# A change to a kernel

A Trainium2 kernel in Tile. Each change is traced through the code before it is run; then its result is given, and at the end why.

## The inputs

From the reference program:

~~~python
D_MODEL = 1024
BATCH = 1
SEQ = 512
DEPTH = 2
CHUNK = 64
N_A_LAYERS = DEPTH // 2
N_B_LAYERS = DEPTH - N_A_LAYERS
A_WIDTH = 2 * D_MODEL
A_GROUP_LEN = 128
A_HEAD_CH = 128
A_HEADS = A_WIDTH // A_HEAD_CH
B_HEAD_DIM = 64
B_HEADS = D_MODEL // B_HEAD_DIM
B_WIDTH = B_HEADS * B_HEAD_DIM
B_PREV_CHUNKS = 8
B_BAND = (B_PREV_CHUNKS + 1) * CHUNK
B_LEFT_PAD = B_PREV_CHUNKS * CHUNK
REL_CLIP = 256
N_REL = 2 * REL_CLIP + 1
EPS = 1e-6
NEG_INF = -1e30
DEPTH_2 = 1
HG_HEADS = 8
HG_DIM = 128
HG_WIDTH = HG_HEADS * HG_DIM
HG_CHUNK = 32
MLA_HEADS = 8
QK_NOPE = 128
QK_ROPE = 64
QK_DIM = QK_NOPE + QK_ROPE
V_DIM = 128
Q_LORA = 3 * D_MODEL // 8
KV_LORA = D_MODEL // 4
MLA_WIDTH = MLA_HEADS * V_DIM
Q_BLOCK = 128
ROPE_THETA = 10000.0
N_BRANCH = 2
IN_SPLITS = (HG_WIDTH, HG_WIDTH, HG_WIDTH, HG_WIDTH,
             Q_LORA, KV_LORA, QK_ROPE, MLA_WIDTH,
             N_BRANCH * D_MODEL)
IN_COLS = sum(IN_SPLITS)
_drawn_inputs = setup_inputs
def setup_inputs(seed=0):
    out = dict(first_inputs(seed))
    for name, value in second_inputs(seed + 1).items():
        if name != "x":
            out[name + "_2"] = value
    return out
def setup_inputs(seed=0):
    import zlib
    import numpy as np
    out = dict(_drawn_inputs(seed))
    spreads = {}
    factors = {'a_norm_g': 3.305,
     'a_ln_g': 8.0,
     'a_ln_b': 8.0,
     'kv_norm_g': 8.0,
     'b_norm_g': 8.0,
     'final_norm_g': 2.71,
     'norm_g_2': 5.962,
     'b_gate_2': 8.0,
     'lb_logits_2': 8.0,
     'hg_norm_g_2': 28.646,
     'q_a_g_2': 8.0,
     'kv_a_g_2': 8.0,
     'final_norm_g_2': 7.745}
    for name, (base, spread) in spreads.items():
        noise = np.random.default_rng([zlib.crc32(name.encode()), seed]).standard_normal(out[name].shape)
        drawn = base * np.exp(spread * noise) if base else spread * noise
        out[name] = __import__('jax').numpy.asarray(drawn.astype(out[name].dtype))
    for name, factor in factors.items():
        out[name] = (out[name] * factor).astype(out[name].dtype)
    return out
~~~

## The kernel

This version passes the check below. Parts that the changes do not touch are left out, as marked.

~~~python
from contextlib import ExitStack
import concourse.bass as bass
import concourse.tile as tile
from concourse import mybir
from concourse._compat import with_exitstack
F32 = mybir.dt.float32
F32R = mybir.dt.float32r
U32 = mybir.dt.uint32
ACTF = mybir.ActivationFunctionType
ALU = mybir.AluOpType
AX = mybir.AxisListType
S = 512
D = 1024
EPS = 1e-6
NEG = -1e30
GAIN_COLS = {"a": 0, "kv": 8, "b": 16, "f": 24, "n2": 32, "f2": 40, "bg": 48, "lb": 64, "hg": 80, "qa": 81, "kva": 84}
N_GAIN = 86
HANK = 639
FILL = [("cq", 0), ("cq", 1), ("cq", 2), ("ckv", 0), ("ckv", 1), ("kr", 0), ("g0", 0), ("g0", 1)]
def chunk_order():
    o = []
    o += [("av", g, j) for g in range(4) for j in range(4)]
    for h in range(9):
        o += [("au", h), ("az", h)]
    o += [("ao", 0, m) for m in range(8)]
    for h in range(9, 16):
        o += [("au", h), ("az", h)]
    o += [("ao", 1, m) for m in range(8)]
    o += [("bv", g, j) for g in range(2) for j in range(4)]
    o += [("bk", m) for m in range(8)]
    o += [("bq", g, j) for g in range(2) for j in range(4)]
    o += [("bz", m) for m in range(8)]
    o += [("bo", m) for m in range(8)]
    o += [("hi", g, j) for g in range(2) for j in range(4)]
    o += [("hz", g, j) for g in range(2) for j in range(4)]
    for h in range(8):
        o += [("hf", h), ("hq", h), FILL[h]]
    o += [("g0", m) for m in range(2, 8)]
    o += [("pa", m) for m in range(4)]
    o += [("vm", 0), ("vm", 1), ("qr", 0), ("qr", 1)]
    o += [("pa", m) for m in range(4, 8)]
    o += [("kn", 0), ("qn", 0), ("mz", 0), ("qn", 1), ("mz", 1), ("mz", 2)]
    o += [("kn", 1), ("qn", 2), ("mz", 3), ("mz", 4), ("qn", 3), ("mz", 5), ("mz", 6), ("mz", 7)]
    o += [("g1", m) for m in range(4)]
    for m in range(4):
        o += [("pb", m), ("g1", m + 4)]
    o += [("pb", m) for m in range(4, 8)]
    o += [("wo", g, j) for g in range(2) for j in range(4)]
    return o
ORDER = chunk_order()
WIDTH = {"qn": 768, "qr": 768}
@with_exitstack
def kernel_body(ctx: ExitStack, tc: tile.TileContext, wall, x_t, gains, ln_gb, ws_t, b_s, hank, c_mats,
                          c_scan, c_hgmask, c_causal, c_cos, c_sin, f2, out):
    nc = tc.nc
    ctx.enter_context(tc.manual_schedule())
    wp = ctx.enter_context(tc.tile_pool(name="wp", bufs=3))
    cp = ctx.enter_context(tc.tile_pool(name="cp", bufs=1))
    up = ctx.enter_context(tc.tile_pool(name="up", bufs=80))
    sp = ctx.enter_context(tc.tile_pool(name="sp", bufs=24))
    dp = ctx.enter_context(tc.tile_pool(name="dp", bufs=4))
    pp = ctx.enter_context(tc.tile_pool(name="pp", bufs=8, space=bass.MemoryType.PSUM))
    dr = ctx.enter_context(tc.tile_pool(name="dr", bufs=1, space=bass.MemoryType.DRAM))
    def U(dt=F32):
        return up.tile([128, S], dt, tag="u", name="u")
    fixed = {}
    def P(k=None):
        if k in fixed:
            return fixed[k]
        return pp.tile([128, S], F32, tag="p", name="p")
    def fix():
        fixed.update({k: P() for k in ("s0", "s1", "st", "t0", "t1", "av", "z0", "z1")})
    def Sm(n=4):
        return sp.tile([128, 16], F32, tag="s", name="s")[:, 0:n]
    def Dt():
        return dp.tile([128, 128], F32, tag="d", name="d")
    def mm(o, l, r, start, stop):
        nc.tensor.matmul(o, l, r, start=start, stop=stop)
    def tsl(t):
        return slice(t * 128, t * 128 + 128)
    act = nc.scalar.activation
    vec = nc.vector
    def tt(o, a, b, op):
        vec.tensor_tensor(o, a, b, op)
    def ts(o, a, s1, op0, s2=None, op1=None):
        if op1 is None:
            vec.tensor_scalar(o, a, s1, None, op0)
        else:
            vec.tensor_scalar(o, a, s1, s2, op0, op1)
    def stt(o, a, s, b, op0, op1):
        vec.scalar_tensor_tensor(o, a, s, b, op0, op1)
    def copy_a(o, a, scale=1.0):
        act(o, a, ACTF.Copy, scale=scale)
    def copy_v(o, a, scale=None):
        if scale is None:
            vec.tensor_copy(o, a)
        else:
            ts(o, a, scale, ALU.mult)
    bg = []
    def pump(n=1):
        for _ in range(n):
            if bg:
                bg.pop(0)()
    def drain():
        while bg:
            bg.pop(0)()
    class Weights:
        def __init__(self):
            self.i = 0
            self.nd = 0
            self.ns = 0
            self.raw = {}
            self.hl = {}
        def load(self):
            i = self.nd
            if i >= len(ORDER):
                return
            n = WIDTH.get(ORDER[i][0], 1024)
            r = wp.tile([128, 1024], F32, tag="raw", name="raw", bufs=3)
            if i == 0:
                nc.sync.dma_start(r[:, 0:512], wall[i, :, 0:512])
                nc.scalar.dma_start(r[:, 512:1024], wall[i, :, 512:1024])
            else:
# ... lines 124 to 126 left out
        def split(self, mid=None):
            i = self.ns
            if i >= len(ORDER):
                return
            while self.nd <= i:
                self.load()
            r, n = self.raw.pop(i)
            h = wp.tile([128, 1024], F32R, tag="wh", name="wh")
            l = wp.tile([128, 1024], F32R, tag="wl", name="wl")
            for a, b in ((0, 512), (512, 1024)) if i == 0 else ((0, n),):
                copy_a(h[:, a:b], r[:, a:b])
                tt(l[:, a:b], r[:, a:b], h[:, a:b], ALU.subtract)
                if mid is not None and a == 0:
                    mid()
            self.hl[i] = (h, l)
            self.ns += 1
        def next(self, key):
            i = self.i
            assert ORDER[i] == key, (i, ORDER[i], key)
            while self.ns <= i + 2 and self.ns < len(ORDER):
                self.split()
            while self.nd <= i + 4 and self.nd < len(ORDER):
                self.load()
            self.i += 1
            pump()
            return self.hl.pop(i)
    W = Weights()
    cm = cp.tile([128, 384], F32, name="cm")
    ident, flip, ones = cm[:, 0:128], cm[:, 128:256], cm[:, 256:384]
    gt = cp.tile([128, N_GAIN], F32, name="gt")
    mhalf = cp.tile([128, 16], F32, name="mhalf")
    def gain(name, m):
        c = GAIN_COLS[name] + m
        return gt[:, c:c + 1]
    nc.sync.dma_start(gt, gains)
    nc.gpsimd.memset(mhalf, -0.5)
    warm = U()
    vec.memset(warm, 0.0)
    copy_a(mhalf[:, 8:9], mhalf[:, 0:1])
    warm_ps = P()
    for _ in range(3):
        mm(warm_ps, warm[:, 0:128], warm, True, True)
    def fm_mm(ps, h, l, xs, w_of, kts, first, last):
        n = len(kts)
        for a, kt in enumerate(kts):
            mm(ps, w_of(h, kt), xs[kt][0], first and a == 0, False)
            mm(ps, w_of(l, kt), xs[kt][0], False, False)
        for a, kt in enumerate(kts):
            mm(ps, w_of(h, kt), xs[kt][1], False, last and a == n - 1)
    def w8(t, kt):
        return t[:, kt * 128:kt * 128 + 128]
    def fm(key, xs):
        h, l = W.next(key)
        ps = P()
        fm_mm(ps, h, l, xs, w8, range(8), True, True)
        return ps
    def fm_late(keys, xs, late=1, mid=None):
        hs = []
        pss = []
        for key in keys:
            h, l = W.next(key)
            ps = P()
            fm_mm(ps, h, l, xs, w8, range(8 - late), True, False)
            if mid is not None:
                mid()
                mid = None
            hs.append((h, l))
            pss.append(ps)
        for (h, l), ps in zip(hs, pss):
            fm_mm(ps, h, l, xs, w8, range(8 - late, 8), False, True)
        return pss
    def tm(name, g, xs, hooks=()):
        pss = [P() for _ in range(4)]
        for j in range(4):
            if j < len(hooks):
                hooks[j]()
            h, l = W.next((name, g, j))
            its = [(i, t) for i in range(2) for t in range(4)]
            if j == 3 and g:
                its = [(i, t) for t in range(4) for i in range(2)]
            for i, t in its:
                kt = 2 * j + i
                wh, wl = h[:, i * 512:i * 512 + 512], l[:, i * 512:i * 512 + 512]
                mm(pss[t], xs[kt][0][:, tsl(t)], wh, kt == 0, False)
                mm(pss[t], xs[kt][0][:, tsl(t)], wl, False, False)
                mm(pss[t], xs[kt][1][:, tsl(t)], wh, False, kt == 7)
        return pss
    class Stats:
        def __init__(self):
            self.acc = None
        def add(self, x, scale=1.0):
            sq = U()
            act(sq, x, ACTF.Square, scale=scale)
            if self.acc is None:
                self.acc = sq
            else:
                nc.gpsimd.tensor_tensor(self.acc, self.acc, sq, ALU.add)
        def add_all(self, xs):
            sq = [U() for _ in xs]
            for o, x in zip(sq, xs):
                act(o, x, ACTF.Square)
            for i in (1, 2, 3):
                nc.gpsimd.tensor_tensor(sq[0], sq[0], sq[i], ALU.add)
            for i in (5, 6, 7, 0):
                tt(sq[4], sq[4], sq[i], ALU.add)
            self.acc = sq[4]
        def cols(self):
            ps = P()
            for t in range(4):
                mm(ps[:, t:t + 1], self.acc[:, tsl(t)], ones[:, 0:1], True, True)
            self.acc = None
            return ps[:, 0:4]
    def rs_col(ms_src, n):
        ms, r = Sm(), Sm()
        ts(ms, ms_src, 1.0 / n, ALU.mult, EPS, ALU.add)
        nc.gpsimd.tensor_tensor(r, ms, mhalf[:, 0:4], ALU.pow)
        return r
    def bcast(rc):
        ps = P()
        for t in range(4):
            dg = Dt()
            ts(dg, ident, rc[:, t:t + 1], ALU.mult)
            mm(ps[:, tsl(t)], ones, dg, True, True)
        o = U()
        copy_a(o, ps)
        return o
    def split_scaled(x, g):
        h, l = U(F32R), U(F32R)
        copy_a(h, x, g)
        stt(l, x, g, h, ALU.mult, ALU.subtract)
        return h, l
    def split_plain(x):
        h, l = U(F32R), U(F32R)
        copy_a(h, x)
        tt(l, x, h, ALU.subtract)
        return h, l
    def normed(x, g, rbc):
        tmp = U()
        stt(tmp, x, g, rbc, ALU.mult, ALU.mult)
        return split_plain(tmp)
    def normed_bg(dst, xs, gs, rbc, per=1):
        tmps = {}
        hs = {}
        def step(i):
            if i < len(xs):
                tmps[i] = U()
                stt(tmps[i], xs[i], gs[i], rbc[0], ALU.mult, ALU.mult)
                hs[i] = U(F32R)
                copy_a(hs[i], tmps[i])
            if i > 0:
                l = U(F32R)
                tt(l, tmps.pop(i - 1), hs[i - 1], ALU.subtract)
                dst.append((hs[i - 1], l))
        n = len(xs) + 1
        for i0 in range(0, n, per):
            bg.append(lambda i0=i0: [step(i) for i in range(i0, min(n, i0 + per))])
    def norm_hooks(stats, box, pre=None):
        def h1():
            box["col"] = (pre or (lambda: rs_col(stats.cols(), D)))()
        def h2():
            box["bc"] = [bcast(box["col"])]
        return h1, h2
    X = []
    XS = []
# ... lines 291 to 298 left out
    def load_mix(i):
        b = U()
        nc.gpsimd.dma_start(b, bass.AP(b_s.tensor, b_s.offset + i * 512, [[0, 128], [1, 512]]))
        bs_t.append(b)
        w = U()
        nc.gpsimd.dma_start(w, ws_t[:, i * 512:i * 512 + 512])
        nc.gpsimd.memset(w.rearrange("p (h t) -> p h t", t=128)[64:128, :, 0:64], 0.0)
        ws_tiles.append(w)
# ... lines 307 to 315 left out
    V = [[None] * 4 for _ in range(4)]
    stats = [cp.tile([128, 24], F32, name=f"bn{t}") for t in range(4)]
    rbox = {}
    XN = []
    def nop():
        pass
    h1, h2 = norm_hooks(st, rbox)
    for g in range(4):
        pss = tm("av", g, XS, ((nop, nop, nop, h1), (nop, h2), (), ())[g])
# ... lines 325 to 343 left out
    def ln_group(g):
        gb, bb = U(), U()
        nc.gpsimd.dma_start(gb, bass.AP(ln_gb.tensor, ln_gb.offset + g * 512, [[0, 128], [1, 512]]))
        nc.gpsimd.dma_start(bb, bass.AP(ln_gb.tensor, ln_gb.offset + 2048 + g * 512, [[0, 128], [1, 512]]))
        def step(t):
            v = V[t][g]
            stt(v, v, mu[t][:, 0:1], gb, ALU.subtract, ALU.mult)
            stt(v, v, lrs[:, t:t + 1], bb, ALU.mult, ALU.add)
        for t in range(4):
            bg.append(lambda t=t: step(t))
    def gm_uz(h):
        ps = fm(("au", h), XN)
        u = U()
        act(u, ps, ACTF.Gelu_apprx_tanh)
        ps = fm(("az", h), XN)
        th, sz = U(), U()
        act(th, ps, ACTF.Tanh, scale=0.5)
        stt(sz, th, 1.0, ps, ALU.add, ALU.mult)
        return u, sz
    def gm_mix(h, u, sz):
        ps = P()
        g, o = h // 4, (h % 4) * 128
        for t in range(4):
            mm(ps[:, tsl(t)], V[t][g][:, o:o + 128], ws_tiles[g][:, o:o + 128], True, True)
        m = U()
        tt(m.rearrange("p (g t) -> p g t", t=128), ps.rearrange("p (g t) -> p g t", t=128),
           bs_t[g][:, o:o + 128].unsqueeze(1).broadcast_to((128, 4, 128)), ALU.add)
        stt(m, m, 0.5, u, ALU.mult, ALU.mult)
        tt(m, m, sz, ALU.mult)
        return split_plain(m)
    ln_group(0)
    pend = None
    Y = []
    X1 = [None] * 8
    for h in range(16):
        if h == 9:
# ... lines 380 to 383 left out
            Y = []
# ... lines 385 to 393 left out
    XK = []
    def a_fin(m, ps):
        tt(X[m], X[m], ps, ALU.add)
        XK.append(split_scaled(X[m], gain("kv", m)))
        stB.add(X[m])
    for m, ps in enumerate(fm_late([("ao", 1, 0), ("ao", 1, 1)], Y)):
        a_fin(m, ps)
    for m in range(2, 8):
        a_fin(m, fm(("ao", 1, m), Y))
    del Y, V
    VB = [[None] * 2 for _ in range(4)]
    XB = []
    for g in range(2):
        pss = tm("bv", g, XK, (nop,) + norm_hooks(stB, rbox) if g == 0 else ())
        if g == 0:
            r1 = rbox["col"]
            r1b = rbox["bc"][0]
            normed_bg(XB, X, [gain("b", kt) for kt in range(8)], [r1b])
        for t in range(4):
            v = U()
            copy_a(v, pss[t], r1[:, t:t + 1])
            VB[t][g] = v
    K = []
    for m in range(8):
        ps = fm(("bk", m), XK)
        k = U()
        tt(k, ps, r1b, ALU.mult)
        K.append(k)
    del XK
    def stack_hl(src, ro, eng):
        o = U(F32R)
        b = 64 - ro
        copy_a(o[ro:ro + 64, 128:512], src[ro:ro + 64, 128:512])
        eng.tensor_tensor(o[b:b + 64, 128:512], src[ro:ro + 64, 128:512], o[ro:ro + 64, 128:512], ALU.subtract)
        return o
    KD, KQ = {}, {}
    def b_dup(h):
        if h < 16:
            src = K[h // 2][64 * (h % 2):64 * (h % 2) + 64, :]
            kd = U()
            nc.sync.dma_start(kd[0:64, :], src)
            nc.sync.dma_start(kd[64:128, :], src)
            KD[h] = kd
    def q_stack(h):
        if h < 16:
            KQ[h] = (stack_hl(Q[h // 2], 64 * (h % 2), nc.gpsimd),) + KQ[h]
    def b_stack(h):
        if h < 16:
            kd = KD[h]
            kh, kl = U(F32R), U(F32R)
            copy_a(kh, kd)
            nc.gpsimd.tensor_tensor(kl, kd, kh, ALU.subtract)
            KQ[h] = kh, kl
    for h in range(3):
        b_dup(h)
    b_stack(0)
    b_stack(1)
    QT = [[None] * 2 for _ in range(4)]
    for g in range(2):
        pss = tm("bq", g, XB)
        for t in range(4):
            q = U()
            (copy_a if t % 2 else copy_v)(q, pss[t], 0.125)
            QT[t][g] = q
    def b_q(m):
        ps = P()
        for t in range(4):
            nc.tensor.transpose(ps[:, tsl(t)], QT[t][m // 4][:, (m % 4) * 128:(m % 4) * 128 + 128], flip)
        q = U()
        (copy_a if m % 2 else copy_v)(q, ps)
        return q
    Q = {}
    def softmax_max(get_in0, get_in1, scale):
        pr = [U(), U(), U()]
        def view(i):
            return (pr[1][:, 384:512], pr[2][:, 0:256], pr[1][:, 0:384], pr[0])[i]
        mx, nm, sm = Sm(), Sm(), Sm()
        for i in (3, 2, 0, 1):
            vec.tensor_tensor_reduce(view(i), get_in0(i), get_in1(i), 1.0, -3e38, ALU.add, ALU.max, mx[:, i:i + 1])
        ts(nm, mx, -scale, ALU.mult)
        return view, nm, sm
    def softmax_exp(view, nm, sm, scale):
        for i in (3, 2, 0, 1):
            act(view(i), view(i), ACTF.Exp, bias=nm[:, i:i + 1], scale=scale, accum_out=sm[:, i:i + 1])
    def softmax_norm(view, nm, sm):
        rs = Sm()
        vec.reciprocal(rs, sm)
        for i in (3, 2, 0, 1):
            ts(view(i), view(i), rs[:, i:i + 1], ALU.mult)
    def score_banks():
        b = [P("s0"), P("s1"), P("st")]
        return lambda i: (b[1][:, 384:512], b[2][:, 256:512], b[1][:, 0:384], b[0])[i]
    def transpose_probs(view, perm):
        b = [P("t0"), P("t1"), P("st")]
        spots = [b[0], b[1][:, 0:384], b[2][:, 0:256], b[1][:, 384:512]]
        for i in (3, 2, 0, 1):
            for kb in range(i + 1):
                nc.tensor.transpose(spots[kb][:, tsl(i - kb)], view(i)[:, tsl(kb)], perm)
        return b
    def evac_probs(b):
        o = [U(), U(), U()]
        copy_a(o[0], b[0])
        vec.tensor_copy(o[1], b[1])
        copy_a(o[2][:, 0:256], b[2][:, 0:256])
        return [o[0], o[1][:, 0:384], o[2][:, 0:256], o[1][:, 384:512]]
    def b_bias(h):
        hb = U()
        nc.sync.dma_start(hb, bass.AP(hank.tensor, hank.offset + h * HANK, [[1, 128], [1, 512]]))
        nc.gpsimd.memset(hb[64:128, 448:512], NEG)
        return hb
    bias_t = {0: b_bias(0), 1: b_bias(1)}
    def b_scores(h):
        m, ro = h // 2, 64 * (h % 2)
        sc = score_banks()
        kd, (qs, kh, kl) = KD.pop(h), KQ.pop(h)
        for i in (3, 2, 0, 1):
            n = 128 * (i + 1)
            if i:
                mm(sc(i), qs[:, tsl(i)], kh[:, 0:n], True, False)
                mm(sc(i), qs[:, tsl(i)], kl[:, 0:n], False, True)
            else:
                mm(sc(i), Q[m][ro:ro + 64, tsl(i)], kd[ro:ro + 64, 0:n], True, True)
        return sc
    def b_soft(h, sc):
        hb = bias_t.pop(h)
        if h + 2 < 16:
            bias_t[h + 2] = b_bias(h + 2)
        return softmax_max(sc, lambda i: hb[:, 384 - 128 * i:512], 1.0)
    def b_av(m, pts):
        ps = P("av")
        for kb in range(4):
            for hh in range(2):
                h = 2 * m + hh
                mm(ps[64 * hh:64 * hh + 64, kb * 128:512], VB[kb][h // 8][:, (h % 8) * 64:(h % 8) * 64 + 64],
                   pts[hh][kb], kb == 0, kb == 3)
        return ps
    def silu2(ps):
        th, sz = U(), U()
        act(th, ps, ACTF.Tanh, scale=0.5)
        stt(sz, th, 1.0, ps, ALU.add, ALU.mult)
        return sz
    def gated(ps, sz):
        y = U()
        stt(y, ps, 0.5, sz, ALU.mult, ALU.mult)
        h, l = U(F32R), U(F32R)
        copy_a(h, y)
        nc.gpsimd.tensor_tensor(l, y, h, ALU.subtract)
        return h, l
    YB = []
    SZ = {}
    PT = {}
    zst = {}
    def z_half(h):
        m = h // 2
        wh, wl, ps = zst[m]
        kts = range(4 * (h % 2), 4 * (h % 2) + 4)
        fm_mm(ps, wh, wl, XB, w8, kts, h % 2 == 0, h % 2 == 1)
    Q[0] = b_q(0)
    q_stack(0)
    q_stack(1)
    for m in range(1, 8):
        Q[m] = b_q(m)
    fix()
    zst[0] = W.next(("bz", 0)) + (P("z0"),)
    z_half(0)
    prev = b_soft(0, b_scores(0))
    softmax_exp(*prev, 1.0)
    softmax_norm(*prev)
    for h in range(16):
        cur = prev
        more, m, mp = h + 1 < 16, h // 2, h // 2 - 1
        av = h % 2 == 0 and h >= 2
        if h:
            z_half(h)
        b_stack(h + 2)
        if more:
            nsc = b_scores(h + 1)
        tb = transpose_probs(cur[0], flip)
        b_dup(h + 3)
        if more:
            prev = b_soft(h + 1, nsc)
        if h % 2:
            SZ[m] = silu2(zst.pop(m)[2])
        if av:
            avp = b_av(mp, (PT.pop(h - 2), PT.pop(h - 1)))
        if h % 2 and more:
            zst[m + 1] = W.next(("bz", m + 1)) + (P(("z0", "z1")[(m + 1) % 2]),)
        q_stack(h + 2)
        PT[h] = evac_probs(tb)
        if more:
            softmax_exp(*prev, 1.0)
        if av:
            YB.append(gated(avp, SZ.pop(mp)))
        if more:
            softmax_norm(*prev)
    fixed.clear()
    gn = Sm(8)
    tt(gn, gt[:, 24:32], gt[:, 32:40], ALU.mult)
    st1, st2 = Stats(), Stats()
    XO = []
    def b_fin(m, ps):
        tt(X[m], X[m], ps, ALU.add)
        XO.append(split_scaled(X[m], gn[:, m:m + 1]))
        st1.add(X[m])
        st2.add(X[m], gain("f", m))
    def last_pair():
        YB.append(gated(b_av(7, (PT.pop(14), PT.pop(15))), SZ.pop(7)))
    for m, ps in enumerate(fm_late([("bo", 0), ("bo", 1)], YB, mid=last_pair)):
        b_fin(m, ps)
    del XB, K, Q, QT, VB
    for m in range(2, 8):
        b_fin(m, fm(("bo", m), YB))
    del YB
    def res_scales():
        r3 = rs_col(st1.cols(), D)
        ms2 = st2.cols()
        a, b = Sm(), Sm()
        tt(a, r3, r3, ALU.mult)
        tt(b, a, ms2, ALU.mult)
        r4 = rs_col(b, D)
        rr = Sm()
        tt(rr, r3, r4, ALU.mult)
        rbox["r3"] = r3
        return rr
    VH = [[None] * 2 for _ in range(4)]
    XN = []
    x3d = dr.tile([128, 4, 1024], F32, name="x3d")
    for g in range(2):
        def h3():
            rbox["r3b"] = [bcast(rbox["r3"])]
        pss = tm("hi", g, XO, (nop,) + norm_hooks(None, rbox, res_scales) + (h3,) if g == 0 else ())
        if g == 0:
            rr = rbox["col"]
            normed_bg(XN, X, [gn[:, kt:kt + 1] for kt in range(8)], rbox["bc"], 3)
        for t in range(4):
            v = U()
            copy_a(v, pss[t], rr[:, t:t + 1])
            VH[t][g] = v
    del XO
    def spill(t):
        o = [U(), U()]
        for g in range(2):
            ps = P()
            for i in range(4):
                nc.tensor.transpose(ps[:, tsl(i)], X3[4 * g + i][:, tsl(t)], ident)
            copy_a(o[g], ps)
            nc.gpsimd.dma_start(x3d[:, t, g * 512:g * 512 + 512], o[g])
        if t == 3:
            X3.clear()
    def make_x3(i):
        for kt in (2 * i, 2 * i + 1):
            x3 = U()
            stt(x3, X[kt], gain("f", kt), rbox["r3b"][0], ALU.mult, ALU.mult)
            X3.append(x3)
    X3 = []
    for i in range(4):
        bg.append(lambda i=i: make_x3(i))
    for t in range(4):
        bg.append(lambda t=t: spill(t))
    lbw = [Sm(8) for _ in range(4)]
    mx8, l0, l1 = Sm(8), gt[:, 64:72], gt[:, 72:80]
    tt(mx8, l0, l1, ALU.max)
    tt(lbw[0], l0, mx8, ALU.subtract)
    tt(lbw[1], l1, mx8, ALU.subtract)
    act(lbw[0], lbw[0], ACTF.Exp)
    act(lbw[1], lbw[1], ACTF.Exp)
    lsum = Sm(8)
    tt(lsum, lbw[0], lbw[1], ALU.add)
    vec.reciprocal(lsum, lsum)
    lb_t = cp.tile([128, 16], F32, name="lb_t")
    lb, lb1 = lb_t[:, 0:8], lb_t[:, 8:16]
    tt(lb, lbw[0], lsum, ALU.mult)
    ts(lb1, lb, -1.0, ALU.mult, 1.0, ALU.add)
    SZ = [[None] * 2 for _ in range(4)]
    for g in range(2):
        pss = tm("hz", g, XN)
        for t in range(4):
            sg = U()
# ... lines 672 to 676 left out
    hg_m = up.tile([128, S], U32, tag="u", name="u")
# ... lines 678 to 682 left out
    def c32(t):
        return t.rearrange("p (n h c) -> p n h c", h=2, c=32)
    def c64(t):
        return t.rearrange("p (n c) -> p n c", c=64)
    class Head:
        pass
    def hg_f(h, ps):
        s = Head()
        s.h = h
        sf = U()
        act(sf, ps, ACTF.Sigmoid)
        s.f = U()
        ts(s.f, sf, lb1[:, h:h + 1], ALU.mult, lb[:, h:h + 1], ALU.add)
        return s
    def hg_q(s, ps):
        sg = U()
        act(sg, ps, ACTF.Sigmoid)
        s.q = U()
        tt(s.q, ps, sg, ALU.mult)
# ... lines 702 to 713 left out
        s.km, s.kp, s.qm, s.qp, s.qq = U(), U(), U(), U(), U()
# ... lines 715 to 718 left out
        def scaled(o, a, n0, n1, c0, c1):
            tt(c64(o)[:, n0:n1:2, :], c64(a)[:, n0:n1:2, :], dn[:, c0:c1:2].unsqueeze(2).broadcast_to((128, (n1 - n0 + 1) // 2, 64)),
               ALU.mult)
# ... lines 722 to 726 left out
    def hg_scores(s):
        ps, pt = P(), P()
# ... lines 729 to 740 left out
        vec.copy_predicated(s.p, hg_m, ps)
    def vh(s, t):
        return VH[t][s.h // 4][:, (s.h % 4) * 128:(s.h % 4) * 128 + 128]
    def hg_state(s):
        ps = P()
        for G in range(3):
            mm(ps[:, tsl(G)], s.kt[:, tsl(G)], vh(s, G), True, True)
        s.w = U()
        vec.tensor_copy(s.w[:, 0:128], ps[:, 0:128])
        for G in (1, 2):
            stt(s.w[:, tsl(G)], s.w[:, tsl(G - 1)], s.dg[:, G - 1:G], ps[:, tsl(G)], ALU.mult, ALU.add)
    def hg_out(s):
        ps = P()
        ss, sq = Sm(), U()
        for G in range(4):
            mm(ps[:, tsl(G)], s.p[:, tsl(G)], vh(s, G), True, G == 0)
            if G:
                mm(ps[:, tsl(G)], s.qq[:, tsl(G)], s.w[:, tsl(G - 1)], False, True)
        for G in range(4):
            act(sq[:, tsl(G)], ps[:, tsl(G)], ACTF.Square, accum_out=ss[:, G:G + 1])
        s.o = ps
        s.r = rs_col(ss, 128)
    def hg_y(s):
        y = U()
        for G in range(4):
            stt(y[:, tsl(G)], s.o[:, tsl(G)], s.r[:, G:G + 1],
                SZ[G][s.h // 4][:, (s.h % 4) * 128:(s.h % 4) * 128 + 128], ALU.mult, ALU.mult)
        s.y = y
    def hg_t(s):
        ps = P()
        for G in range(4):
            nc.tensor.transpose(ps[:, tsl(G)], s.y[:, tsl(G)], ident)
        YA.append(split_scaled(ps, gain("hg", 0)))
    cos_t, sin_t, caus = U(), U(), U()
# ... lines 775 to 777 left out
    def rope(ps):
        a, b, o = U(), U(), U()
        tt(a, ps, cos_t, ALU.mult)
        for j in range(4):
            i = j ^ 1
            tt(b[32 * j:32 * j + 32], ps[32 * i:32 * i + 32], sin_t[32 * j:32 * j + 32], ALU.mult)
        tt(o, a, b, ALU.add)
        return o
    hb_g = Sm(16)
    ts(hb_g, gt[:, 48:64], 0.5, ALU.mult)
    def gate_out(ps, col):
        o = U()
        act(o, ps, ACTF.Tanh, bias=hb_g[:, col:col + 1], scale=0.5)
        return o
    def gate(key, col):
        return gate_out(fm(key, XN), col)
    YA, G0, cq, ckv = [], [], [], []
    stq, stk = Stats(), Stats()
    def fill(h):
        key = FILL[h]
        ps = fm(key, XN)
        if key[0] == "kr":
            rbox["kp"] = rope(ps)
        elif key[0] == "g0":
            G0.append(gate_out(ps, key[1]))
        else:
            c = U()
            copy_a(c, ps)
            (stq if key[0] == "cq" else stk).add(ps)
            (cq if key[0] == "cq" else ckv).append(c)
    prev = prev2 = None
    for h in range(10):
        if h < 8:
            s = hg_f(h, fm(("hf", h), XN))
        else:
            s = None
            G0.append(gate(("g0", 2 * h - 14), 2 * h - 14))
        if prev is not None:
            hg_scores(prev)
        if prev2 is not None:
            hg_y(prev2)
        if h < 8:
            hg_q(s, fm(("hq", h), XN))
        else:
            G0.append(gate(("g0", 2 * h - 13), 2 * h - 13))
        if prev is not None:
            hg_state(prev)
        if prev2 is not None:
            hg_t(prev2)
        if h < 8:
            hg_prep(s)
            fill(h)
        if prev is not None:
            hg_out(prev)
        prev, prev2 = s, prev
    del VH, pm, kma, scan_m, hg_m, SZ
    kp = rbox["kp"]
    rq, rk = rs_col(stq.cols(), 384), rs_col(stk.cols(), 256)
    G0.append(gate(("g0", 6), 6))
    rqb, rkb = bcast(rq), bcast(rk)
    CQ, CK = [], []
    normed_bg(CK, ckv, [gain("kva", m) for m in range(2)], [rkb])
    normed_bg(CQ, cq, [gain("qa", m) for m in range(3)], [rqb])
    G0.append(gate(("g0", 7), 7))
    MA = []
    def proj_a(m):
        ps = fm(("pa", m), YA)
        stt(G0[m], G0[m], 1.0, ps, ALU.add, ALU.mult)
        MA.append(G0[m])
    for m in range(4):
        proj_a(m)
    VM = [[None] * 2 for _ in range(4)]
    for g in range(2):
        h, l = W.next(("vm", g))
        for t in range(4):
            ps = P()
            for kt in range(2):
                wh, wl = h[:, kt * 512:kt * 512 + 512], l[:, kt * 512:kt * 512 + 512]
                mm(ps, CK[kt][0][:, tsl(t)], wh, kt == 0, False)
                mm(ps, CK[kt][0][:, tsl(t)], wl, False, False)
                mm(ps, CK[kt][1][:, tsl(t)], wh, False, kt == 1)
            v = U()
            copy_a(v, ps)
            VM[t][g] = v
    def small_fm(h, l, j, xs):
        n = len(xs)
        ps = P()
        fm_mm(ps, h, l, xs, lambda w, kt: w[:, (j * n + kt) * 128:(j * n + kt) * 128 + 128], range(n), True, True)
        return ps
    QR = []
    for i in range(2):
        h, l = W.next(("qr", i))
        for j in range(2):
            QR.append(rope(small_fm(h, l, j, CQ)))
    for m in range(4, 8):
        proj_a(m)
    del YA
    QN, KN = {}, {}
    def load_kn(i):
        h, l = W.next(("kn", i))
        for j in range(4):
            k = U()
            copy_a(k, small_fm(h, l, j, CK))
            KN[4 * i + j] = k
    def load_qn(i):
        h, l = W.next(("qn", i))
        for j in range(2):
            q = U()
            copy_a(q, small_fm(h, l, j, CQ))
            QN[2 * i + j] = q
    QS = {}
    def m_stack(h):
        if h < 8:
            QS[h] = stack_hl(QR[h // 2], 64 * (h % 2), vec)
    def m_scores(h):
        sc = score_banks()
        ro = 64 * (h % 2)
        qs = QS.pop(h)
        for i in (3, 2, 0, 1):
            n = 128 * (i + 1)
            mm(sc(i), QN[h][:, tsl(i)], KN[h][:, 0:n], True, False)
            if i:
                mm(sc(i), qs[:, tsl(i)], kph[:, 0:n], False, False)
                mm(sc(i), qs[:, tsl(i)], kpl[:, 0:n], False, True)
            else:
                mm(sc(i), QR[h // 2][ro:ro + 64, tsl(i)], kp[ro:ro + 64, 0:n], False, True)
        del QN[h], KN[h]
        m_stack(h + 2)
        return softmax_max(sc, lambda i: caus[:, 384 - 128 * i:512], 192.0 ** -0.5)
    def m_av(h, pt):
        ps = P("av")
        for kb in range(4):
            mm(ps[:, kb * 128:512], VM[kb][h // 4][:, (h % 4) * 128:(h % 4) * 128 + 128], pt[kb], kb == 0, kb == 3)
        return ps
    YM = []
    SZ = {}
    kph, kpl = split_plain(kp)
    m_stack(0)
    m_stack(1)
    load_kn(0)
    load_qn(0)
    prev = m_scores(0)
    softmax_exp(*prev, 192.0 ** -0.5)
    softmax_norm(*prev)
    last = None
    for h in range(8):
        cur = prev
        if h + 1 < 8:
            if h + 1 == 4:
                load_kn(1)
            if (h + 1) % 2 == 0:
                load_qn((h + 1) // 2)
            prev = m_scores(h + 1)
            softmax_exp(*prev, 192.0 ** -0.5)
            softmax_norm(*prev)
        SZ[h] = silu2(fm(("mz", h), XN))
        pt = evac_probs(transpose_probs(cur[0], ident))
        if last is not None:
            YM.append(gated(m_av(h - 1, last), SZ.pop(h - 1)))
        last = pt
    G1 = [gate(("g1", 0), 8)]
    YM.append(gated(m_av(7, last), SZ.pop(7)))
    for m in range(1, 4):
        G1.append(gate(("g1", m), 8 + m))
    MG = []
    for m in range(8):
        ps = fm(("pb", m), YM)
        b = U()
        stt(b, G1[m], 1.0, ps, ALU.add, ALU.mult)
        tt(b, b, MA[m], ALU.add)
        MG.append(split_scaled(b, 0.5))
        if m < 4:
            G1.append(gate(("g1", m + 4), 12 + m))
    del XN, YM, MA, G1
    X4 = [[U(), U()] for _ in range(4)]
    gb = [U(), U()]
    for g in range(2):
        nc.gpsimd.dma_start(gb[g], bass.AP(f2.tensor, f2.offset + g * 512, [[0, 128], [1, 512]]))
        for t in range(4):
            nc.gpsimd.dma_start(X4[t][g], x3d[:, t, g * 512:g * 512 + 512])
    ss, ms, rf = Sm(8), Sm(4), Sm(4)
    def o_sum(g, t, ps):
        x = X4[t][g]
        tt(x, x, ps, ALU.add)
        act(U(), x, ACTF.Square, accum_out=ss[:, 4 * g + t:4 * g + t + 1])
    pss = tm("wo", 0, MG)
    for t in range(4):
        o_sum(0, t, pss[t])
        ts(ms[:, t:t + 1], ss[:, t:t + 1], 1.0 / D, ALU.mult, EPS, ALU.add)
        tt(X4[t][0], X4[t][0], gb[0], ALU.mult)
    pss = tm("wo", 1, MG)
    for t in range(4):
        o_sum(1, t, pss[t])
        m, r = ms[:, t:t + 1], rf[:, t:t + 1]
        stt(m, ss[:, 4 + t:5 + t], 1.0 / D, m, ALU.mult, ALU.add)
        nc.gpsimd.tensor_tensor(r, m, mhalf[:, 0:1], ALU.pow)
        copy_a(X4[t][0], X4[t][0], r)
        stt(X4[t][1], X4[t][1], r, gb[1], ALU.mult, ALU.mult)
        nc.scalar.dma_start(out[t * 128:t * 128 + 128, 0:512], X4[t][0])
        nc.sync.dma_start(out[t * 128:t * 128 + 128, 512:1024], X4[t][1])
def pack(inputs):
    import numpy as np
    f = {k: np.asarray(v) for k, v in inputs.items()}
    aw, ao = f["a_w_in"][0], f["a_w_out"][0]
    wkv, wqz, bo = f["w_kv"], f["b_w_qz"][0], f["b_w_out"][0]
    w2, uq, ukv = f["w_in_2"][0], f["w_uq_2"][0], f["w_ukv_2"][0]
    pa, pb, wo = f["w_proj_a_2"][0], f["w_proj_b_2"][0], f["w_out_2"][0]
    def fmaj(w, c, r=0):
        return w[r:r + 1024, c:c + 128].reshape(8, 128, 128).transpose(1, 0, 2)
    def tmaj(w, c, j):
        return w[j * 256:j * 256 + 256, c:c + 512].reshape(2, 128, 512).transpose(1, 0, 2)
    def low(w):
        return w.reshape(-1, 128, w.shape[1]).transpose(1, 0, 2)
    def chunk(key):
        n, a = key[0], key[1]
        if n == "av":
            return tmaj(aw, 2048 + 512 * a, key[2])
        if n == "bv":
            return tmaj(wkv, 1024 + 512 * a, key[2])
        if n == "bq":
            return tmaj(wqz, 512 * a, key[2])
        if n == "hi":
            return tmaj(w2, 2048 + 512 * a, key[2])
        if n == "hz":
            return tmaj(w2, 3072 + 512 * a, key[2])
        if n == "wo":
            return tmaj(wo, 512 * a, key[2])
        if n == "ao":
            return fmaj(ao, 128 * key[2], 1024 * a)
        if n == "kr":
            kr = w2[:, 4736:4800]
            return fmaj(np.concatenate([kr, kr], axis=1), 0)
        if n == "vm":
            return low(np.concatenate([ukv[:, h * 256 + 128:h * 256 + 256] for h in range(4 * a, 4 * a + 4)], axis=1))
        if n == "kn":
            return np.stack([low(ukv[:, h * 256:h * 256 + 128]) for h in range(4 * a, 4 * a + 4)], axis=1)
        if n == "qn":
            return np.stack([low(uq[:, h * 192:h * 192 + 128]) for h in (2 * a, 2 * a + 1)], axis=1)
        if n == "qr":
            return np.stack([low(np.concatenate([uq[:, h * 192 + 128:h * 192 + 192] for h in (2 * q, 2 * q + 1)], axis=1))
                             for q in (2 * a, 2 * a + 1)], axis=1)
        src, base = {"au": (aw, 0), "az": (aw, 4096), "bk": (wkv, 0), "bz": (wqz, 1024), "bo": (bo, 0),
                     "hf": (w2, 1024), "hq": (w2, 0), "cq": (w2, 4096), "ckv": (w2, 4480),
                     "mz": (w2, 4800), "g0": (w2, 5824), "g1": (w2, 6848), "pa": (pa, 0), "pb": (pb, 0)}[n]
        return fmaj(src, base + 128 * a)
    wall = np.zeros((len(ORDER), 128, 1024), np.float32)
    for i, key in enumerate(ORDER):
        c = chunk(key).reshape(128, -1)
        wall[i, :, :c.shape[1]] = c
    def cols(v):
        return np.asarray(v).reshape(-1, 128).T
# ... lines 1029 to 1053 left out
def kernel(**inputs):
# ... lines 1055 to 1061 left out
    args = [nc.dram_tensor(k, a.shape, _mybir.dt.from_np(a.dtype), kind="ExternalInput").ap() for k, a in arrays.items()]
    out = nc.dram_tensor("out_0_dram", (512, 1024), _mybir.dt.float32, kind="ExternalOutput").ap()
# ... lines 1064 to 1068 left out
~~~

## The check

Each version is built for the chip and then run in the instruction-level simulator with its race detector on. The run must end, and the outputs must be finite and agree with the reference within bounds. A version can fail by a data race, a semaphore race, a deadlock, NaN or inf, wrong values, a read of memory that it has not written, or a refusal by the build. The simulator fills memory that was never written with NaN and refuses most reads of bytes that still belong to an earlier tile. Tile gives a tile its slot at its first write; tiles of one tag take their slots in the order in which the code first writes them, while other ready work may be reordered; a deadlock over slots is found when the kernel is built. The race detector takes semaphore waits and drains, with what follows from them, as order. Queue order serves between TensorE's matmuls and transposes, except in the row-tile case below; on another engine it does not order a compute instruction's write after an earlier compute instruction's read, whatever the distance. It also counts as data races, when nothing orders them, two engines on one PSUM bank and 32-partition quadrant, reads included; two matmuls from different row tiles of one tiling mode into one bank and quadrant; and two Pool instructions in which different Q7 cores both read or both write the same 16 partitions, the cores being counted from each operand's start partition. A wait on an engine's compute instruction covers its earlier compute instructions. Most reads of SBUF or PSUM bytes last written under another tensor's name are refused, padding included.

## Change 1, to the kernel above

~~~diff
--- before.py
+++ after.py
@@ -37,10 +37,9 @@
         o += [("hf", h), ("hq", h), FILL[h]]
     o += [("g0", m) for m in range(2, 8)]
     o += [("pa", m) for m in range(4)]
-    o += [("vm", 0), ("vm", 1), ("qr", 0), ("qr", 1)]
-    o += [("pa", m) for m in range(4, 8)]
-    o += [("kn", 0), ("qn", 0), ("mz", 0), ("qn", 1), ("mz", 1), ("mz", 2)]
-    o += [("kn", 1), ("qn", 2), ("mz", 3), ("mz", 4), ("qn", 3), ("mz", 5), ("mz", 6), ("mz", 7)]
+    o += [("vm", 0), ("vm", 1), ("qr", 0), ("pa", 4), ("kn", 0), ("qn", 0)]
+    o += [("pa", 5), ("pa", 6), ("qr", 1), ("pa", 7)]
+    o += [("mz", 0), ("qn", 1), ("mz", 1), ("kn", 1), ("mz", 2), ("qn", 2), ("mz", 3), ("mz", 4), ("qn", 3), ("mz", 5), ("mz", 6), ("mz", 7)]
     o += [("g1", m) for m in range(4)]
     for m in range(4):
         o += [("pb", m), ("g1", m + 4)]
@@ -58,7 +57,7 @@
     cp = ctx.enter_context(tc.tile_pool(name="cp", bufs=1))
     up = ctx.enter_context(tc.tile_pool(name="up", bufs=80))
     sp = ctx.enter_context(tc.tile_pool(name="sp", bufs=24))
-    dp = ctx.enter_context(tc.tile_pool(name="dp", bufs=4))
+    dp = ctx.enter_context(tc.tile_pool(name="dp", bufs=8))
     pp = ctx.enter_context(tc.tile_pool(name="pp", bufs=8, space=bass.MemoryType.PSUM))
     dr = ctx.enter_context(tc.tile_pool(name="dr", bufs=1, space=bass.MemoryType.DRAM))
     def U(dt=F32):
@@ -68,6 +67,10 @@
         if k in fixed:
             return fixed[k]
         return pp.tile([128, S], F32, tag="p", name="p")
+    rot = []
+    def P3():
+        rot.append(0)
+        return P(("z0", "z1", "av")[len(rot) % 3])
     def fix():
         fixed.update({k: P() for k in ("s0", "s1", "st", "t0", "t1", "av", "z0", "z1")})
     def Sm(n=4):
@@ -175,9 +178,9 @@
             mm(ps, w_of(h, kt), xs[kt][1], False, last and a == n - 1)
     def w8(t, kt):
         return t[:, kt * 128:kt * 128 + 128]
-    def fm(key, xs):
+    def fm(key, xs, bank=None):
         h, l = W.next(key)
-        ps = P()
+        ps = (bank or P)()
         fm_mm(ps, h, l, xs, w8, range(8), True, True)
         return ps
     def fm_late(keys, xs, late=1, mid=None):
@@ -448,13 +451,6 @@
         b_dup(h)
     b_stack(0)
     b_stack(1)
-    QT = [[None] * 2 for _ in range(4)]
-    for g in range(2):
-        pss = tm("bq", g, XB)
-        for t in range(4):
-            q = U()
-            (copy_a if t % 2 else copy_v)(q, pss[t], 0.125)
-            QT[t][g] = q
     def b_q(m):
         ps = P()
         for t in range(4):
@@ -548,17 +544,30 @@
         wh, wl, ps = zst[m]
         kts = range(4 * (h % 2), 4 * (h % 2) + 4)
         fm_mm(ps, wh, wl, XB, w8, kts, h % 2 == 0, h % 2 == 1)
-    Q[0] = b_q(0)
-    q_stack(0)
-    q_stack(1)
-    for m in range(1, 8):
+    QT = [[None] * 2 for _ in range(4)]
+    def q_first():
+        for m in range(4):
+            Q[m] = b_q(m)
+            if m == 0:
+                q_stack(0)
+                q_stack(1)
+    def soft_first():
+        v = b_soft(0, b_scores(0))
+        softmax_exp(*v, 1.0)
+        softmax_norm(*v)
+        rbox["b"] = v
+    for g in range(2):
+        pss = tm("bq", g, XB, (nop, q_first, soft_first) if g else ())
+        for t in range(4):
+            q = U()
+            (copy_a if t % 2 else copy_v)(q, pss[t], 0.125)
+            QT[t][g] = q
+    zst[0] = W.next(("bz", 0)) + (P(),)
+    z_half(0)
+    for m in range(4, 8):
         Q[m] = b_q(m)
+    prev = rbox.pop("b")
     fix()
-    zst[0] = W.next(("bz", 0)) + (P("z0"),)
-    z_half(0)
-    prev = b_soft(0, b_scores(0))
-    softmax_exp(*prev, 1.0)
-    softmax_norm(*prev)
     for h in range(16):
         cur = prev
         more, m, mp = h + 1 < 16, h // 2, h // 2 - 1
@@ -846,6 +855,11 @@
         MA.append(G0[m])
     for m in range(4):
         proj_a(m)
+    def split_ps(ps):
+        h, l = U(F32R), U(F32R)
+        copy_a(h, ps)
+        tt(l, ps, h, ALU.subtract)
+        return h, l
     VM = [[None] * 2 for _ in range(4)]
     for g in range(2):
         h, l = W.next(("vm", g))
@@ -856,87 +870,130 @@
                 mm(ps, CK[kt][0][:, tsl(t)], wh, kt == 0, False)
                 mm(ps, CK[kt][0][:, tsl(t)], wl, False, False)
                 mm(ps, CK[kt][1][:, tsl(t)], wh, False, kt == 1)
-            v = U()
-            copy_a(v, ps)
-            VM[t][g] = v
+            if t < 3:
+                VM[t][g] = split_ps(ps)
+            else:
+                VM[t][g] = U()
+                copy_a(VM[t][g], ps)
     def small_fm(h, l, j, xs):
         n = len(xs)
-        ps = P()
+        ps = P3()
         fm_mm(ps, h, l, xs, lambda w, kt: w[:, (j * n + kt) * 128:(j * n + kt) * 128 + 128], range(n), True, True)
         return ps
     QR = []
-    for i in range(2):
+    def load_qr(i):
         h, l = W.next(("qr", i))
         for j in range(2):
             QR.append(rope(small_fm(h, l, j, CQ)))
-    for m in range(4, 8):
-        proj_a(m)
-    del YA
     QN, KN = {}, {}
     def load_kn(i):
         h, l = W.next(("kn", i))
         for j in range(4):
-            k = U()
-            copy_a(k, small_fm(h, l, j, CK))
-            KN[4 * i + j] = k
+            KN[4 * i + j] = split_ps(small_fm(h, l, j, CK))
     def load_qn(i):
         h, l = W.next(("qn", i))
         for j in range(2):
-            q = U()
-            copy_a(q, small_fm(h, l, j, CQ))
-            QN[2 * i + j] = q
+            QN[2 * i + j] = split_ps(small_fm(h, l, j, CQ))
     QS = {}
     def m_stack(h):
         if h < 8:
-            QS[h] = stack_hl(QR[h // 2], 64 * (h % 2), vec)
+            QS[h] = stack_hl(QR[h // 2], 64 * (h % 2), nc.gpsimd)
+    D0 = {}
+    def m_first(h):
+        if h < 8:
+            D0[h] = Dt(), Dt()
+            for o, (a, b) in zip(D0[h], (QN[h], KN[h])):
+                nc.gpsimd.tensor_tensor(o, a[:, 0:128], b[:, 0:128], ALU.add)
     def m_scores(h):
         sc = score_banks()
         ro = 64 * (h % 2)
-        qs = QS.pop(h)
+        qs, (qh, ql), (kh, kl), (q0, k0) = QS.pop(h), QN.pop(h), KN.pop(h), D0.pop(h)
         for i in (3, 2, 0, 1):
             n = 128 * (i + 1)
-            mm(sc(i), QN[h][:, tsl(i)], KN[h][:, 0:n], True, False)
             if i:
+                mm(sc(i), qh[:, tsl(i)], kh[:, 0:n], True, False)
+                mm(sc(i), qh[:, tsl(i)], kl[:, 0:n], False, False)
+                mm(sc(i), ql[:, tsl(i)], kh[:, 0:n], False, False)
                 mm(sc(i), qs[:, tsl(i)], kph[:, 0:n], False, False)
                 mm(sc(i), qs[:, tsl(i)], kpl[:, 0:n], False, True)
             else:
+                mm(sc(i), q0, k0, True, False)
                 mm(sc(i), QR[h // 2][ro:ro + 64, tsl(i)], kp[ro:ro + 64, 0:n], False, True)
-        del QN[h], KN[h]
-        m_stack(h + 2)
-        return softmax_max(sc, lambda i: caus[:, 384 - 128 * i:512], 192.0 ** -0.5)
+        return sc
+    def m_soft(sc):
+        return softmax_max(sc, lambda i: caus[:, 384 - 128 * i:512], MSC)
+    def m_evac(b):
+        hl, p3 = [], Dt()
+        src = (b[0], b[1][:, 0:384], b[2][:, 0:256])
+        for ps in src:
+            n = ps.shape[1]
+            hl.append((U(F32R)[:, 0:n], U(F32R)[:, 0:n]))
+        for (h, l), ps in zip(hl, src):
+            copy_a(h, ps)
+            tt(l, ps, h, ALU.subtract)
+        copy_a(p3, b[1][:, 384:512])
+        return hl, p3
     def m_av(h, pt):
-        ps = P("av")
-        for kb in range(4):
-            mm(ps[:, kb * 128:512], VM[kb][h // 4][:, (h % 4) * 128:(h % 4) * 128 + 128], pt[kb], kb == 0, kb == 3)
+        hl, p3 = pt
+        ps = P3()
+        c = slice((h % 4) * 128, (h % 4) * 128 + 128)
+        for kb in range(3):
+            (vh, vl), (ph, pl), o = VM[kb][h // 4], hl[kb], ps[:, kb * 128:512]
+            mm(o, vh[:, c], ph, kb == 0, False)
+            mm(o, vl[:, c], ph, False, False)
+            mm(o, vh[:, c], pl, False, False)
+        mm(ps[:, 384:512], VM[3][h // 4][:, c], p3, False, True)
         return ps
+    MSC = 192.0 ** -0.5
+    kph, kpl = split_plain(kp)
+    load_qr(0)
+    m_stack(0)
+    m_stack(1)
+    proj_a(4)
+    load_kn(0)
+    load_qn(0)
+    m_first(0)
+    m_first(1)
+    proj_a(5)
+    prev = m_soft(m_scores(0))
+    softmax_exp(*prev, MSC)
+    proj_a(6)
+    softmax_norm(*prev)
+    load_qr(1)
+    m_stack(2)
+    proj_a(7)
+    del YA
     YM = []
     SZ = {}
-    kph, kpl = split_plain(kp)
-    m_stack(0)
-    m_stack(1)
-    load_kn(0)
-    load_qn(0)
-    prev = m_scores(0)
-    softmax_exp(*prev, 192.0 ** -0.5)
-    softmax_norm(*prev)
-    last = None
+    fix()
     for h in range(8):
         cur = prev
-        if h + 1 < 8:
-            if h + 1 == 4:
-                load_kn(1)
-            if (h + 1) % 2 == 0:
-                load_qn((h + 1) // 2)
-            prev = m_scores(h + 1)
-            softmax_exp(*prev, 192.0 ** -0.5)
+        more = h < 7
+        zps = fm(("mz", h), XN, P3)
+        if more:
+            nsc = m_scores(h + 1)
+        tb = transpose_probs(cur[0], ident)
+        if more:
+            prev = m_soft(nsc)
+        SZ[h] = silu2(zps)
+        if h:
+            avp = m_av(h - 1, pt)
+        if more:
+            softmax_exp(*prev, MSC)
+        if h:
+            YM.append(gated(avp, SZ.pop(h - 1)))
+        if h in (0, 2, 4):
+            load_qn(h // 2 + 1)
+        if h == 1:
+            load_kn(1)
+        pt = m_evac(tb)
+        m_stack(h + 3)
+        if more:
             softmax_norm(*prev)
-        SZ[h] = silu2(fm(("mz", h), XN))
-        pt = evac_probs(transpose_probs(cur[0], ident))
-        if last is not None:
-            YM.append(gated(m_av(h - 1, last), SZ.pop(h - 1)))
-        last = pt
+        m_first(h + 2)
+    fixed.clear()
     G1 = [gate(("g1", 0), 8)]
-    YM.append(gated(m_av(7, last), SZ.pop(7)))
+    YM.append(gated(m_av(7, pt), SZ.pop(7)))
     for m in range(1, 4):
         G1.append(gate(("g1", m), 8 + m))
     MG = []
@@ -965,16 +1022,21 @@
         o_sum(0, t, pss[t])
         ts(ms[:, t:t + 1], ss[:, t:t + 1], 1.0 / D, ALU.mult, EPS, ALU.add)
         tt(X4[t][0], X4[t][0], gb[0], ALU.mult)
-    pss = tm("wo", 1, MG)
-    for t in range(4):
-        o_sum(1, t, pss[t])
-        m, r = ms[:, t:t + 1], rf[:, t:t + 1]
-        stt(m, ss[:, 4 + t:5 + t], 1.0 / D, m, ALU.mult, ALU.add)
-        nc.gpsimd.tensor_tensor(r, m, mhalf[:, 0:1], ALU.pow)
+    def o_store(t):
+        r = rf[:, t:t + 1]
         copy_a(X4[t][0], X4[t][0], r)
         stt(X4[t][1], X4[t][1], r, gb[1], ALU.mult, ALU.mult)
         nc.scalar.dma_start(out[t * 128:t * 128 + 128, 0:512], X4[t][0])
         nc.sync.dma_start(out[t * 128:t * 128 + 128, 512:1024], X4[t][1])
+    pss = tm("wo", 1, MG)
+    for t in range(4):
+        o_sum(1, t, pss[t])
+        if t:
+            o_store(t - 1)
+        m = ms[:, t:t + 1]
+        stt(m, ss[:, 4 + t:5 + t], 1.0 / D, m, ALU.mult, ALU.add)
+        nc.gpsimd.tensor_tensor(rf[:, t:t + 1], m, mhalf[:, 0:1], ALU.pow)
+    o_store(3)
 def pack(inputs):
     import numpy as np
     f = {k: np.asarray(v) for k, v in inputs.items()}
~~~

### Trace

1. The hunks, in order.
   - `chunk_order` interleaves `vm`, `qr`, `pa`, `kn`, `qn` and `mz` differently.
   - `dp` goes from 4 to 8 buffers.
   - `P3` rotates over keys `z1`, `av`, `z0`, and `fm` takes a `bank`.
   - The `bq` projection moves, with `q_first` and `soft_first` as hooks. `zst[0]` takes a plain `P()`, and `fix()` comes later.
   - `split_ps` makes F32R pairs for VM (t<3), KN and QN, all of tag `u`.
   - `m_first`, `D0` and `m_evac` use tag `d`. The stack subtraction moves to Pool.
   - The MLA prologue runs before the last `proj_a` calls, and the loop is reordered under `fix()`.
   - The output stores move into `o_store`, one t late.

2. Does the call order match `ORDER`? After `proj_a(3)` come vm0, vm1, qr0, pa4, kn0, qn0, pa5, pa6, qr1, pa7. The loop then takes mz0, qn1 (h=0), mz1, kn1 (h=1), mz2, qn2 (h=2), mz3, mz4, qn3 (h=4), mz5, mz6, mz7. Every key agrees with the list, so the assert in `next` holds.

3. Are Q and the key stacks written before `soft_first`? The hook at j=1 of g=1 calls `b_q(0..3)`, which reads `QT[t][0]`, filled after g=0. `q_stack(0)` uses `KQ[0]` from `b_stack(0)`. At j=2, `b_scores(0)` reads Q[0], KD[0] and KQ[0], all of them written. `b_q(4..7)` reads `QT[t][1]` after the loop.

4. PSUM banks in that part. Four banks belong to `pss`, and three more go to the scores at j=2, giving 7 of 8. `zst[0]` holds a plain bank across `fix()`, which names 8 further tiles. Their first writes are:
   - s0, st and s1 in `b_scores(1)`;
   - t0 and t1 in the h=0 transposes;
   - z1 at h=2 (`z_half(2)`), then av at h=2 and z0 at h=4.

   With `zst[0]`, six banks are held through h=1. `silu2` reads `zst[0]` at h=1, before z1 needs a seventh. A free bank is therefore present for every first write here.

5. `u` slots in the B part, of 80. At `soft_first` the holders are X 8, XB 16, VB 8, K 7, QT[.][0] 4 at most, Q 4, KD 3, KQ 6, bias 3 and pr 3. The total is 62. Adding QT[.][1] 4 and Q[4..7] 4 gives 70 at the most, which fits.

6. SBUF bytes per partition.
   - `up` is 80*2048 = 163840.
   - `wp` is 9*4096 = 36864.
   - `sp` is 24*64 = 1536.
   - `dp` is 8*512 = 4096.
   - Printed `cp` tiles are 1536+344+64+4*96+64 = 2392.

   The sum is 208728, against about 208 KiB by the Trainium skill's SBUF page. That leaves about 4,100 bytes. Padding, and any `cp` tiles in omitted lines, are not shown, so this sum fits as printed.

7. Next are the `u` slots in the MLA prologue. F32R pairs also come from `U(F32R)`, tag `u`. After `vm`, the tiles with a later reader are:
   - XN, 8 pairs, read by `mz` and `g1`: 16.
   - `cos_t`, `sin_t` (for `load_qr(1)`) and `caus`: 3.
   - G0[0..7], which become MA in place and are read at `pb`: 8.
   - YA, 8 pairs, read in full by each `proj_a`, the last being `proj_a(7)`: 16.
   - CQ, 3 pairs, read by qr1 and qn1..3: 6.
   - CK, 2 pairs, read by kn1: 4.
   - kp, read by every head's block 0: 1.
   - VM: t<3 gives 3*2 pairs = 12, plus 2 plain for t=3: 14. The old code had 8.

   These add up to 68.

8. Continue by hand. `kph, kpl = split_plain(kp)` brings 70. `load_qr(0)` leaves two QR tiles, 72, with rope temporaries a and b coming and going. `m_stack(0)` and `m_stack(1)` make two QS tiles, 74. `proj_a(4)` writes into G0[4] and frees nothing of YA.

9. `load_kn(0)` then runs `KN[4 * i + j] = split_ps(small_fm(h, l, j, CK))` four times, with `h, l = U(F32R), U(F32R)` each time. The count goes 76 (j=0), 78 (j=1), 80 (j=2). At j=3, `copy_a(h, ps)` is the first write of the 81st live tile in a tag of 80 slots.

10. Can any of the 80 be given back early? KN[0..2] are read by `m_scores(0..2)`, and QS[0] by `m_scores(0)`. The nearest release is QS[0], together with KN[0], in `m_scores(0)`. That call needs QN[0], whose `split_ps` first writes come later in the same tag than KN[3]. It also needs D0[0], which adds the high and low parts of QN[0], and those of KN[0]. So this release lies behind the waiting write.

11. Could YA be released first? It needs `proj_a(5..7)`. The bank tag `p` is first-written in code order: the qn banks, the pa5 bank, the three score banks, the pa6 bank. The score banks' first writes need `qh` of QN[0], so pa6 and pa7 cannot overtake. `cos_t`/`sin_t` wait for `load_qr(1)`, which comes later still. CK waits for kn1 and CQ for qn3, both inside the loop. The cycle is closed: KN[3] waits for a slot, every slot's last reader follows QN[0], and QN[0] follows KN[3] in tag order. Even if KN[3] were admitted, QN would bring 86 and `pr` 89.

12. A check on the old layout tests the method. VM 8 and QR 4 with YA live give 16+3+8+16+6+4+1+8+4 = 66. YA was gone before KN existed, so the same counting leaves that version ample room.

13. The remaining places, briefly. `D0` for two heads takes 4 of 8 `d` slots, and `m_evac` adds one. The Pool adds in `m_first` and `stack_hl` read SBUF only, which Pool may do. `m_evac` reads PSUM on ScalarE and VectorE, into whole tiles sliced to n. `o_store(t-1)` reads `rf` after the `pow` of t-1. `m_av` covers columns 384:512 by all four kb, and its first matmul spans the whole bank, so accumulation starts properly. None of these brings an earlier fault.

14. Weighing. The `u` tag needs 82 live tiles by the end of `load_kn(0)` against 80 slots, on every schedule, and no release can come ahead of it. Slot deadlocks are found at build time, before any value or race can show. Byte space is tight but adds up. The forecast is a deadlock over `u` slots at the fourth key pair.

Verdict before the run: it deadlocks (chance of passing: 5 in 100).

### Result

The version deadlocked.

~~~text
DeadlockException: Deadlock detected!
Tile u_8270 (needed by I-8272, InstActivation from kernel.py::96) is waiting for a slot of tag 'u' (without tag= or offset=, a tile's tag is its name) of pool 'up' (bufs=80); all of that tag's slots are held by u_5510, u_5514, u_5516, u_5520, u_5522, u_5556, u_5558, u_5562, u_5564, u_5568, u_5570, u_5604, u_5606, u_5610, u_5612, u_5614, u_6058, u_6059, u_6060, u_6493, u_6494, u_6690, u_6691, u_6886, u_6887, u_7083, u_7084, u_7151, u_7284, u_7285, u_7350, u_7478, u_7479, u_7544, u_7595, u_7653, u_7668, u_7669, u_7721, u_7759, u_7766, u_7767, u_7819, u_7859, u_7886, u_7896, u_7898, u_7932, u_796 [cut]
Tile raw_8320 (needed by I-8321, InstDMACopy from kernel.py::127) is waiting for a slot of tag 'raw' (without tag= or offset=, a tile's tag is its name) of pool 'wp' (bufs=3); all of that tag's slots are held by raw_8196, raw_8228, raw_8278.
If the tiles on a line above must be live at the same time, raise bufs= for their tag or give some of them another tag.
  line 1126, in kernel: with _tile.TileContext(nc) as tc:
~~~

## Trying a fix

Step 9 found it: `u_8270`, needed by `copy_a` at line 96, is KN[3]'s `h`; the 80 holders' list is cut. `raw_8320` waits behind it. A repair must remove ten live tiles from the prologue's 89; deferring VM's 14 past `proj_a(7)` keeps the interleaving.

~~~diff
--- before.py
+++ after.py
@@ -38,6 +38,6 @@
     o += [("g0", m) for m in range(2, 8)]
     o += [("pa", m) for m in range(4)]
-    o += [("vm", 0), ("vm", 1), ("qr", 0), ("pa", 4), ("kn", 0), ("qn", 0)]
-    o += [("pa", 5), ("pa", 6), ("qr", 1), ("pa", 7)]
+    o += [("qr", 0), ("pa", 4), ("kn", 0), ("qn", 0)]
+    o += [("pa", 5), ("pa", 6), ("qr", 1), ("pa", 7), ("vm", 0), ("vm", 1)]
     o += [("mz", 0), ("qn", 1), ("mz", 1), ("kn", 1), ("mz", 2), ("qn", 2), ("mz", 3), ("mz", 4), ("qn", 3), ("mz", 5), ("mz", 6), ("mz", 7)]
     o += [("g1", m) for m in range(4)]
@@ -862,5 +862,5 @@
         return h, l
     VM = [[None] * 2 for _ in range(4)]
-    for g in range(2):
+    def load_vm(g):
         h, l = W.next(("vm", g))
         for t in range(4):
@@ -947,4 +947,5 @@
     MSC = 192.0 ** -0.5
     kph, kpl = split_plain(kp)
+    drain()
     load_qr(0)
     m_stack(0)
@@ -964,4 +965,6 @@
     proj_a(7)
     del YA
+    load_vm(0)
+    load_vm(1)
     YM = []
     SZ = {}
~~~

Without VM the prologue peaks at 73 `u` tiles, in the first rope of `load_qr(1)`. YA's 16 go before VM's 14 come, so the loop starts at 69 and peaks at 78 at the end of h=2. `drain()` runs the CQ steps that the two `vm` pumps used to run, so `small_fm` sees three pairs. The margin of two slots and races or value faults in the reordered loop, hidden until now, are the remaining risks; a pass is likely. Chance of passing: 82 in 100.

The patched version passed the check.

The run confirms that nothing else in the build or the simulator stops this version; it was not run on a chip. It cures the shortage, but gives up the place of VM right after `proj_a(3)`, which VM had before the change too, and the spreading of the last CQ steps. "ten live tiles from the prologue's 89" is false: counted in code order the need peaks at 87, in the first rope of `load_qr(1)`, so seven suffice. The hidden faults feared did not appear.

## Why change 1 failed

The deciding rule comes from the check's text: a tile takes its slot at its first write, and tiles of one tag take them in code order, so no later tile can bring forward the release that an earlier one waits for. Before the change, all eight `proj_a` calls stood ahead of `load_kn(0)`, and K and Q were one tile each.

On a chip. The build stops while the instructions are being ordered, so no program exists and nothing reaches a chip.

The trace in hindsight. The forecast was right, by the true cause. Steps 7 to 9 decided it, and their counts hold. Step 11 closes the cycle through YA and the order of QN. Its 86 is the count after QN; its 89 adds `pr` without taking off the five tiles that `m_scores(0)` gives back, so it overstates a need that is over 80 in any case. Step 6 rested on unknown padding; the patched version keeps the same pools and was built, so the space suffices. Steps 3 to 5 and 13 concern lines that the patched version retains, and its pass showed no fault in them.

To carry over. When a phase is moved ahead of the last readers of an older phase, or single tiles become high and low pairs, count the live tiles of the shared tag at each first write from there on. Where every slot is taken, check that the release which the write waits for does not depend on a later first write of that tag.
